# A change to a kernel

A Trainium2 kernel in raw Bass. Each change is traced through the code before it is run; then its result is given, and at the end why.

## The inputs

From the reference program:

~~~python
D_MODEL = 1024
BATCH = 1
SEQ = 1024
DEPTH = 1
MEM_LEN = 256
GROUP_WIDTH = 384
MIX_WIDTH = 4 * GROUP_WIDTH
SSD_HEAD_DIM = 64
SSD_HEADS = GROUP_WIDTH // SSD_HEAD_DIM
SSD_GROUPS = 2
SSD_STATE = 128
SSD_CONV = 4
SSD_CHUNK = 128
SSD_CONV_CH = GROUP_WIDTH + 2 * SSD_GROUPS * SSD_STATE
DT_MIN = 0.001
DT_MAX = 0.1
SC_WIDTH = 3
ATT_HEAD_DIM = 64
ATT_HEADS = 6
ATT_WIDTH = ATT_HEADS * ATT_HEAD_DIM
DILATED_PATTERNS = ((128, 1), (512, 4), (2048, 16))
CF_KERNEL = 31
IN_SIZES = (GROUP_WIDTH, SSD_CONV_CH, SSD_HEADS,
            GROUP_WIDTH, GROUP_WIDTH, GROUP_WIDTH,
            ATT_WIDTH, ATT_WIDTH, ATT_WIDTH,
            GROUP_WIDTH, GROUP_WIDTH)
N_IN = 6 * GROUP_WIDTH + SSD_CONV_CH + SSD_HEADS + 3 * ATT_WIDTH
CA_HEADS = 4
CA_HEAD_DIM = D_MODEL // CA_HEADS
N_EXPERT_GROUPS = 4
EXPERTS_PER_GROUP = 8
N_EXPERTS = N_EXPERT_GROUPS * EXPERTS_PER_GROUP
TOP_K = 2
EXPERT_HIDDEN = D_MODEL // 2
MOE_BLOCK = 256
RMS_EPS = 1e-6
LN_EPS = 1e-5
~~~

The reference program's inputs, by name, type and shape:

~~~text
x: float32 [1, 1024, 1024]
mem: float32 [1, 256, 1024]
norm_mix: float32 [1, 1024]
w_in: float32 [1, 1024, 4358]
ssd_conv_w: float32 [1, 4, 896]
ssd_conv_b: float32 [1, 896]
ssd_dt_bias: float32 [1, 6]
ssd_a_log: float32 [1, 6]
ssd_d: float32 [1, 6]
ssd_norm: float32 [1, 384]
sc_conv_w: float32 [1, 3, 384]
attn_q_norm: float32 [1, 64]
attn_k_norm: float32 [1, 64]
cf_conv_w: float32 [1, 31, 384]
cf_conv_b: float32 [1, 384]
cf_ln_g: float32 [1, 384]
cf_ln_b: float32 [1, 384]
w_out: float32 [1, 1536, 1024]
norm_ca: float32 [1, 1024]
norm_mem: float32 [1, 1024]
ca_wq: float32 [1, 1024, 1024]
ca_wkv: float32 [1, 1024, 2048]
ca_q_norm: float32 [1, 256]
ca_k_norm: float32 [1, 256]
ca_wo: float32 [1, 1024, 1024]
norm_ffn: float32 [1, 1024]
router_group_w: float32 [1, 1024, 4]
router_group_b: float32 [1, 4]
router_expert_w: float32 [1, 1024, 32]
router_expert_b: float32 [1, 32]
exp_w_gate: float32 [1, 32, 1024, 512]
exp_w_up: float32 [1, 32, 1024, 512]
exp_w_down: float32 [1, 32, 512, 1024]
~~~

## The kernel

This version passes the check below. Parts that the changes do not touch are left out, as marked.

~~~python
from collections import namedtuple
from contextlib import ExitStack
import numpy as np
import concourse.bass as bass
import concourse.mybir as mybir
from concourse.alu_op_type import AluOpType as ALU
F32 = mybir.dt.float32
I32 = mybir.dt.int32
ACT = mybir.ActivationFunctionType
LN_EXP = "natural_log_exp_and_others"
AX = mybir.AxisListType.X
ds = bass.ds
P = 128
D = 1024
SEQ = 1024
MEM = 256
KD = D // P
NT = SEQ // P
GW = 384
GT = GW // P
HEADS = 6
SSD_NG = 2
HD = 64
XBC_T = 7
# ... lines 25 to 27 left out
NE = NG * EPG
# ... lines 29 to 55 left out
AT_QT, AT_KT, AT_V, AT_Z, AT_DT = 10240, 13312, 16384, 19456, 22528
AT_B = 22592
ARENA = 53100
def done(t, m=1, n=None):
    return (t + 2) * m + (m if n is None else n + 1)
class Env:
    pass
def bc(ap, shape):
    return ap.to_broadcast(shape)
def cut(ap, t):
    return ap[:, ds(t, 1), :].rearrange("p o n -> p (o n)")
# ... lines 67 to 83 left out
def phase_tokens(nc, e):
    A = e.A
    HT = A(AT_HT, KD, SEQ)
    QT, KT = A(AT_QT, GT, SEQ), A(AT_KT, GT, SEQ)
    V, Z, DT = A(AT_V, NT, GW), A(AT_Z, NT, GW), A(AT_DT, NT, HEADS)
    at = AT_B
    W = A(at, KD, TOK_COLS); at += KD * TOK_COLS
# ... lines 91 to 93 left out
    Y = [A(at + 1536 * p, 1536) for p in (0, 1)]; at += 3072
# ... lines 95 to 101 left out
    e.feat_ld = e.sems("feat_ld", "w_ld0 w_ld1 w_ld2")
    assert at + 64 <= ARENA - 3 * D
    S = e.sems("tok", "const_ld par_ld row_ld w_ld0 w_ld1 w_ld2 x_ld0 x_ld1 tab_init tab_st r_ready h_ready T_psum hT_ready ht_copied "
# ... lines 105 to 111 left out
    with nc.Block() as block:
        @block.sync
        def _(sp):
# ... lines 115 to 122 left out
            with sp.Fori(1, half) as i:
                for p in (0, 1):
                    t = 2 * i + p
                    sp.wait_ge(S.h_ready, done(t - 2))
                    sp.dma_start(X[p], e.d.x[ds(t * P, P), :]).then_inc(x_ld[p], 16)
# ... lines 128 to 134 left out
        def _(g):
# ... lines 136 to 142 left out
            with g.Fori(0, half) as i:
                for p in (0, 1):
                    t = 2 * i + p
                    g.wait_ge(S.hT_ready, done(t))
                    g.tensor_copy(HT[:, :, ds(t * P, P)], HC[p]).then_inc(S.ht_copied, 1)
        @block.scalar
        def _(act):
            def rms(p, n):
# ... lines 151 to 153 left out
                rstd(act, rs[:, p:p + 1], ss[:, p:p + 1], D, e.eps_rms).then_inc(S.r_ready, 1)
            def body(i, p, last):
                t = 2 * i + p
                if not last:
                    rms(1 - p, 16 * i + 16 * (p + 1))
                act.wait_ge(S.qk_psum, done(t - 2))
                for n in range(3):
                    act.wait_ge(S.proj_psum, done(t, 3, n))
                    act.activation(Y[p][:, 512 * n:512 * n + 512], PP[n], ACT.Copy).then_inc(S.y_ready, 1)
                act.drain()
                act.wait_ge(S.qss_ready, done(t))
                rstd(act, qr, qss, HD, e.eps_rms).then_inc(S.qr_ready, 1)
                act.activation(cut(Z, t), Y[p][:, 3 * GW:4 * GW], ACT.Copy)
                act.activation(cut(V, t), Y[p][:, 2 * GW:3 * GW], ACT.Copy)
                act.drain()
# ... lines 169 to 179 left out
            def transposes(p, t):
                pe.wait_ge(S.h_ready, done(t))
                pe.wait_ge(S.hT_ready, done(t - 1))
                for k in range(KD):
                    ins = pe.transpose(PH[:, k * P:(k + 1) * P], H[p][:, k * P:(k + 1) * P], e.ident)
                ins.then_inc(S.T_psum, 1)
            def body(i, p, last, first=False):
                t = 2 * i + p
                pe.wait_ge(S.hT_ready, done(t))
                for n in range(3):
                    if first:
                        pe.wait_ge((S.w_ld0, S.w_ld1, S.w_ld2)[n], 16)
                    pe.wait_ge(S.y_ready, done(t - 1, 3, n))
                    for k in range(KD):
                        ins = pe.matmul(PP[n], HC[p][:, k, :], W[:, k, 512 * n:512 * n + 512], start=k == 0, stop=k == KD - 1)
                    ins.then_inc(S.proj_psum, 1)
                pe.wait_ge(S.dt_done, done(t - 1))
                for k in range(KD):
                    ins = pe.matmul(PDT, HC[p][:, k, :], W[:, k, 4 * GW:TOK_COLS], start=k == 0, stop=k == KD - 1)
                ins.then_inc(S.dt_psum, 1)
                if not last:
                    transposes(1 - p, t + 1)
                pe.wait_ge(S.qn_ready, done(t))
                pe.wait_ge(S.qk_done, done(t - 1))
                for k in range(2 * GT):
                    ins = pe.transpose(PQK[:, k * P:(k + 1) * P], Y[p][:, k * P:(k + 1) * P], e.ident)
                ins.then_inc(S.qk_psum, 1)
# ... lines 207 to 217 left out
        def _(v):
            def scale_h(p, t):
                v.wait_ge(S.r_ready, done(t))
                v.wait_ge(S.T_psum, done(t - 2))
                v.tensor_scalar(H[p], X[p], rs[:, p:p + 1], None, ALU.mult).then_inc(S.h_ready, 1)
            def evac_h(p, t):
# ... lines 224 to 226 left out
                v.tensor_tensor(HC[p], PH.rearrange("p (k n) -> p k n", n=P),
                                bc(e.pcol("g_mix", KD).unsqueeze(2), [P, KD, P]), ALU.mult).then_inc(S.hT_ready, 1)
            def body(i, p, last):
                t = 2 * i + p
                if not last:
                    scale_h(1 - p, t + 1)
                v.wait_ge(S.y_ready, done(t, 3, 1))
                v.tensor_tensor(SQ, Y[p][:, 0:2 * GW], Y[p][:, 0:2 * GW], ALU.mult)
                v.drain()
                v.tensor_reduce(qss, SQ.rearrange("p (h n) -> p h n", n=HD), AX, ALU.add).then_inc(S.qss_ready, 1)
                v.wait_ge(S.qr_ready, done(t))
                newton(v, qr, qss, qt, HD)
                yq = Y[p][:, 0:2 * GW].rearrange("p (h n) -> p h n", n=HD)
                v.tensor_tensor(yq, yq, bc(qr.unsqueeze(2), [P, 12, HD]), ALU.mult).then_inc(S.qn_ready, 1)
                if not last:
                    evac_h(1 - p, t + 1)
                v.wait_ge(S.dt_psum, done(t))
                v.tensor_tensor(cut(DT, t), PDT, e.rowp("dt_b", HEADS), ALU.add).then_inc(S.dt_done, 1)
                v.wait_ge(S.qk_psum, done(t))
                for n, (T, g) in enumerate(((QT, "att_q"), (KT, "att_k"))):
                    ins = v.tensor_scalar(T[:, :, ds(t * P, P)], PQK[:, n * GW:(n + 1) * GW].rearrange("p (k n) -> p k n", n=P),
                                          e.pcol(g, 1), None, ALU.mult)
                ins.then_inc(S.qk_done, 1)
                v.drain()
# ... lines 251 to 263 left out
def phase_features(nc, e):
    A = e.A
    HT, Z = A(AT_HT, KD, SEQ), A(AT_Z, NT, GW)
    at = AT_B
    UP = A(at, GT, SEQ + 32); at += GT * (SEQ + 32)
    U2 = A(e.at_U2, GT, SEQ); YSC = A(e.at_YSC, GT, SEQ); XBC = A(e.at_XBC, XBC_T, SEQ)
    at = e.at_XBC + XBC_T * SEQ
    W = e.W_feat
# ... lines 272 to 279 left out
    S = e.sems("feat", "pads f_psum f_evac u_ready sc_done acc_ready silu_done")
    w_ld = e.feat_ld
    with nc.Block() as block:
        @block.sync
        def _(sp):
            def load(n, j):
                sp.wait_ge(S.f_psum, n + 1)
                sp.dma_start(W[j].rearrange("p k n -> p (k n)"), e.d.w_feat[ds(n, 1)].rearrange("o p n -> p (o n)")).then_inc(w_ld[j], 16)
# ... lines 288 to 298 left out
        def _(g):
# ... lines 300 to 304 left out
            g.sem_inc(S.pads, 1)
# ... lines 306 to 326 left out
        def _(act):
# ... lines 328 to 343 left out
            def xbc(m, i, j):
# ... lines 345 to 347 left out
                act.activation(cut(XBC, m) if not isinstance(m, int) else XBC[:, m, :], AC[j], ACT.Silu).then_inc(S.silu_done, 1)
# ... lines 349 to 355 left out
        def _(v):
# ... lines 357 to 365 left out
            def gate(c):
                v.wait_ge(S.f_evac, 2 * c + 4)
                v.tensor_tensor(UP[:, ds(c, 1), CFP:CFP + SEQ].rearrange("p o n -> p (o n)"), AS, EG, ALU.mult).then_inc(S.u_ready, 1)
# ... lines 369 to 378 left out
            def short(c):
# ... lines 380 to 385 left out
                v.tensor_tensor(cut(YSC, c), cut(YSC, c), SCT, ALU.mult).then_inc(S.sc_done, 1)
# ... lines 387 to 389 left out
            with v.Fori(1, GT) as c:
# ... lines 391 to 397 left out
            with v.Fori(0, XBC_T // 2) as i:
# ... lines 399 to 401 left out
def phase_ssd(nc, e):
    A = e.A
    XBC = A(e.at_XBC, XBC_T, SEQ)
    Z, DT = A(AT_Z, NT, GW), A(AT_DT, NT, HEADS)
    Y_T = A(e.at_CAT_SSD, GT, SEQ)
    at = e.at_XBC + XBC_T * SEQ
    XC = [A(at + 896 * p, XBC_T, P) for p in (0, 1)]; at += 1792
    XB = A(at, 640); at += 640
    RD = A(at, HEADS, P); at += 768
    EX = A(at, HEADS, P); at += 768
    MT = A(at, HEADS, P); at += 768
    CB = A(at, SSD_NG, P); at += 256
    XDT = A(at, HEADS, HD); at += GW
    XDD = A(at, HEADS, HD); at += GW
    Y = A(at, HEADS, HD); at += GW
    T2 = A(at, HEADS, HD); at += GW
    YN = A(at, GW); at += GW
    ST = A(at, HEADS, HD); at += GW
    TS = A(at, NT, HEADS); at += 48
    DA = A(at, NT, HEADS); at += 48
    AN = A(at, HEADS); at += 8
    CS = A(at, 3, HEADS); at += 24
    ssy, ry = A(at, 1), A(at + 1, 1); at += 2
    assert at <= ARENA
    S = e.sems("ssd", "dt_abs dt_exp dt_one dt_ln a_exp da_ready xc_ready tr_psum xb_ready rd_ready cb_psum cb_read d_psum d_exp "
               "cs_exp mt_ready xdt_ready xdd_ready y_psum yo_psum st_psum y_read st_ready ss_ready r_ready yn_ready yT_psum yT_done")
    PTR = e.PS[:, 0:2, :].rearrange("p a b -> p (a b)")[:, 0:640]
    PYT = e.PS[:, 1, P:P + GW]
    PCB = e.PS[:, 2, 0:SSD_NG * P]
    PCS = e.PS[:, 7, GW:GW + 3 * HEADS]
    PDD = e.PS[:, 3:5, 0:GW]
    PY, PYO, PST = e.PS[:, 5, 0:GW], e.PS[:, 6, 0:GW], e.PS[:, 7, 0:GW]
    JG = HEADS // SSD_NG
    JW = JG * HD
    with nc.Block() as block:
# ... lines 437 to 440 left out
        def _(g):
            prime(g, S.xc_ready)
            with g.Fori(0, NT // 2) as i:
                for p in (0, 1):
                    c = 2 * i + p
                    g.wait_ge(S.st_psum, done(c - 2))
                    g.tensor_copy(XC[p], XBC[:, :, ds(c * P, P)]).then_inc(S.xc_ready, 1)
        @block.scalar
        def _(act):
            act.preload_act_table_set(LN_EXP)
            act.wait_ge(S.dt_abs, 1)
            act.activation(TS, TS, ACT.Exp, scale=-1.0).then_inc(S.dt_exp, 1)
            act.activation(AN, e.rowp("a_log", HEADS), ACT.Exp).then_inc(S.a_exp, 1)
            act.wait_ge(S.dt_one, 1)
            act.activation(TS, TS, ACT.Ln).then_inc(S.dt_ln, 1)
            prime(act, S.xb_ready, S.d_exp, S.cs_exp, S.r_ready)
            with act.Fori(0, NT) as c:
                act.wait_ge(S.tr_psum, done(c))
                act.wait_ge(S.y_read, done(c - 1))
                act.wait_ge(S.st_psum, done(c - 1))
                act.activation(XB, PTR, ACT.Copy).then_inc(S.xb_ready, 1)
                act.wait_ge(S.cb_psum, done(c))
                act.activation(CS.rearrange("p a h -> p (a h)"), PCS, ACT.Exp).then_inc(S.cs_exp, 1)
                act.wait_ge(S.d_psum, done(c))
                act.wait_ge(S.mt_ready, done(c - 1))
                act.activation(EX.rearrange("p (a h) n -> p a (h n)", a=2), PDD, ACT.Exp).then_inc(S.d_exp, 1)
                act.wait_ge(S.ss_ready, done(c))
                rstd(act, ry, ssy, GW, e.eps_rms).then_inc(S.r_ready, 1)
# ... lines 469 to 512 stand in the diff
            v.drain()
            v.tensor_tensor(TS, TS, DT, ALU.max).then_inc(S.dt_abs, 1)
            v.wait_ge(S.dt_exp, 1)
            v.tensor_scalar(TS, TS, 1.0, None, ALU.add).then_inc(S.dt_one, 1)
            v.wait_ge(S.dt_ln, 1)
            v.tensor_scalar(DT, DT, 0.0, None, ALU.max)
            v.drain()
            v.tensor_tensor(DT, DT, TS, ALU.add)
            v.wait_ge(S.a_exp, 1)
            v.tensor_scalar(AN, AN, -1.0, None, ALU.mult)
            v.memset(ST, 0.0)
            v.drain()
            v.tensor_tensor(DA, DT, bc(AN.unsqueeze(1), [P, NT, HEADS]), ALU.mult)
# ... lines 526 to 535 stand in the diff
                v.tensor_tensor(XDT, xs, per_head(cut(DT, c), HD), ALU.mult).then_inc(S.xdt_ready, 1)
                v.drain()
                v.wait_ge(S.d_exp, done(c))
# ... lines 539 to 544 stand in the diff
                v.wait_ge(S.yo_psum, done(c))
                v.tensor_tensor(Y, PYO.rearrange("p (h n) -> p h n", n=HD), per_head(CS[:, 0, :], HD), ALU.mult)
                v.tensor_tensor(T2, xs, per_head(e.rowp("ssd_d", HEADS), HD), ALU.mult)
                v.drain()
                v.wait_ge(S.y_psum, done(c))
                v.tensor_tensor(Y, Y, PY.rearrange("p (h n) -> p h n", n=HD), ALU.add)
                v.drain()
                v.tensor_tensor(Y, Y, T2, ALU.add).then_inc(S.y_read, 1)
                v.tensor_tensor(ST, ST, per_head(CS[:, 2, :], HD), ALU.mult)
                v.drain()
                v.wait_ge(S.st_psum, done(c))
                v.tensor_tensor(ST, ST, PST.rearrange("p (h n) -> p h n", n=HD), ALU.add).then_inc(S.st_ready, 1)
                y = Y.rearrange("p h n -> p (h n)")
                v.tensor_tensor(y, y, cut(Z, c), ALU.mult)
                v.drain()
# ... lines 560 to 570 stand in the diff
    at = e.at_XBC
    ATT = A(at, NT, GW); at += NT * GW
    QP = A(at, SEQ); at += SEQ
    KP = A(at, SEQ); at += SEQ
    VP = A(at, NT, P); at += SEQ
# ... lines 576 to 584 stand in the diff
    NS = 2 * NT
    e.ATT = ATT
    with nc.Block() as block:
        @block.sync
        def _(sp):
            pass
# ... lines 591 to 602 stand in the diff
                h, i, p = s // NT, s % NT, s % 2
                g = NS * j + s
                pe.wait_ge(S.m_ready, done(g - 2))
                rows = slice(h * HD, (h + 1) * HD)
                n = (i + 1) * P
                for a in range(0, n, 512):
                    b = min(n, a + 512)
                    ins = pe.matmul(PSS[p][:, a:b], QP[rows, i * P:(i + 1) * P], KP[rows, a:b], start=True, stop=True)
                ins.then_inc(S.s_psum, 1)
            def transposes(j, s):
                i, p = s % NT, s % 2
                g = NS * j + s
                pe.wait_ge(S.p_ready, done(g))
                pe.wait_ge(S.pt_ready, done(g - 1))
                for k in range(i + 1):
                    ins = pe.transpose(PTT[:, k * P:(k + 1) * P], PR[p][:, k * P:(k + 1) * P], e.ident)
                ins.then_inc(S.t_psum, 1)
            def values(j, s):
# ... lines 621 to 640 stand in the diff
                i, p = s % NT, s % 2
                g = NS * j + s
                n = (i + 1) * P
                v.wait_ge(S.s_psum, done(g))
                v.wait_ge(S.p_ready, done(g - 2))
                v.sem_inc(S.settled, 1)
                v.tensor_tensor_reduce(SM[p][:, 0:n], PSS[p][:, 0:n], e.mask[:, SEQ - n:SEQ], 1.0, -BIG, ALU.add, ALU.max, mx[:, p:p + 1])
                v.drain()
                v.tensor_scalar(mx[:, p:p + 1], mx[:, p:p + 1], -1.0, None, ALU.mult).then_inc(S.m_ready, 1)
            def output(j, s):
# ... lines 651 to 667 stand in the diff
            def probs(j, s):
                i, p = s % NT, s % 2
                g = NS * j + s
                n = (i + 1) * P
                act.wait_ge(S.m_ready, done(g))
# ... lines 673 to 679 stand in the diff
                n = (i + 1) * P
                act.wait_ge(S.t_psum, done(g))
                act.wait_ge(S.o_psum, done(g - 2))
# ... lines 683 to 693 stand in the diff
    CF = A(e.at_CAT_CF, GT, SEQ)
    AT_T = A(e.at_CAT_ATT, GT, SEQ)
    ATT = e.ATT
    at = AT_QT
    XC = A(at, GT, SEQ); at += GT * SEQ
    SQ = A(at, GT, SEQ); at += GT * SEQ
    R = A(at, SEQ); at += SEQ
    assert at <= AT_Z
    e.W_out = A(e.at_XBC + NT * GW, len(e.CAT) * GT, D)
    e.XI = [A(e.at_work_out + D * p, D) for p in (0, 1)]
    e.out_ld = e.sems("out_ld", "w_ld x_ld0 x_ld1")
    S = e.sems("cf", "mu_psum xc_ready sq_ready var_psum r_ready n_ready at_psum at_done")
    with nc.Block() as block:
        @block.sync
        def _(sp):
            sp.dma_start(e.W_out, e.d.w_out.rearrange("(k p) n -> p k n", p=P)).then_inc(e.out_ld.w_ld, 16)
            for p in (0, 1):
                sp.dma_start(e.XI[p], e.d.x[p * P:(p + 1) * P, :]).then_inc((e.out_ld.x_ld0, e.out_ld.x_ld1)[p], 16)
        @block.gpsimd
# ... lines 713 to 715 left out
        def _(pe):
            for h in range(2):
                for k in range(GT):
                    ins = pe.matmul(e.PS[:, h, :], e.ones, U2[:, k, 512 * h:512 * h + 512], start=k == 0, stop=k == GT - 1)
            ins.then_inc(S.mu_psum, 1)
            for t in range(NT):
# ... lines 722 to 724 left out
                for k in range(GT):
                    ins = pe.transpose(e.PS[:, q, k * P:(k + 1) * P], ATT[:, t, k * P:(k + 1) * P], e.ident)
                ins.then_inc(S.at_psum, 1)
            pe.wait_ge(S.sq_ready, 1)
            for h in range(2):
                for k in range(GT):
                    ins = pe.matmul(e.PS[:, 2 + h, :], e.ones, SQ[:, k, 512 * h:512 * h + 512], start=k == 0, stop=k == GT - 1)
            ins.then_inc(S.var_psum, 1)
        @block.vector
        def _(v):
            v.wait_ge(S.mu_psum, 1)
            for k in range(GT):
                v.scalar_tensor_tensor(XC[:, k, :], e.pair(0), -1.0 / GW, U2[:, k, :], ALU.mult, ALU.add)
            v.drain()
            v.tensor_tensor(SQ, XC, XC, ALU.mult).then_inc(S.sq_ready, 1)
            v.wait_ge(S.r_ready, 1)
            v.tensor_tensor(XC, XC, bc(R.unsqueeze(1), [P, GT, SEQ]), ALU.mult)
            v.drain()
            v.sem_inc(S.n_ready, 1)
        @block.scalar
        def _(act):
            for t in range(NT):
                act.wait_ge(S.at_psum, t + 1)
                act.activation(AT_T[:, :, t * P:(t + 1) * P], e.PS[:, 4 + t % 4, 0:GW].rearrange("p (k n) -> p k n", n=P), ACT.Copy).then_inc(S.at_done, 1)
            act.wait_ge(S.var_psum, 1)
            rstd(act, R, e.pair(1), GW, e.eps_ln).then_inc(S.r_ready, 1)
            act.wait_ge(S.n_ready, 1)
            act.preload_act_table(ACT.Silu)
            for k in range(GT):
                act.activation(CF[:, k, :], XC[:, k, :], ACT.Silu, scale=e.pcol("ln_g", GT)[:, k:k + 1], bias=e.pcol("ln_b", GT)[:, k:k + 1])
def phase_out(nc, e):
    A = e.A
# ... lines 757 to 759 left out
    W, XI = e.W_out, e.XI
    CC = [A(e.at_work_out + 2 * D + NC * P * p, NC, P) for p in (0, 1)]
    S = e.sems("out", "cc_ready o_psum x1_ready")
    x_ld = [e.out_ld.x_ld0, e.out_ld.x_ld1]
    e.W_mem, e.X_mem = A(e.at_ca, KD, 512), [A(e.at_X1 - 2 * D + D * p, D) for p in (0, 1)]
    e.mem_ld = e.sems("mem_ld", "x_ld w_ld0")
    with nc.Block() as block:
        @block.sync
        def _(sp):
# ... lines 769 to 771 left out
            with sp.Fori(1, NT // 2) as i:
                for p in (0, 1):
                    t = 2 * i + p
                    sp.wait_ge(S.x1_ready, done(t - 2))
                    sp.dma_start(XI[p], e.d.x[ds(t * P, P), :]).then_inc(x_ld[p], 16)
        @block.gpsimd
        def _(g):
            prime(g, (S.cc_ready, len(CAT)))
            with g.Fori(0, NT // 2) as i:
                for p in (0, 1):
                    t = 2 * i + p
                    g.wait_ge(S.o_psum, done(t - 2))
                    for n, c in enumerate(CAT):
                        g.tensor_copy(CC[p][:, n * GT:(n + 1) * GT, :], c[:, :, ds(t * P, P)]).then_inc(S.cc_ready, 1)
# ... lines 786 to 789 left out
        def _(pe):
            prime(pe, S.o_psum)
            pe.wait_ge(e.out_ld.w_ld, 16)
            with pe.Fori(0, NT // 2) as i:
                for p in (0, 1):
# ... lines 795 to 800 left out
                    ins.then_inc(S.o_psum, 1)
        @block.vector
        def _(v):
            prime(v, S.x1_ready)
            with v.Fori(0, NT // 2) as i:
                for p in (0, 1):
                    t = 2 * i + p
                    v.wait_ge(S.o_psum, done(t))
                    v.wait_ge(x_ld[p], 16 * i + 16)
                    v.tensor_tensor(cut(X1, t), e.pair(p), XI[p], ALU.add).then_inc(S.x1_ready, 1)
def phase_memory(nc, e):
    A = e.A
    KM, VM = A(e.at_KM, KD, MEM), A(e.at_VM, 2, D)
    at = ARENA - KD * (2 * D + NG + NE)
# ... lines 815 to 817 left out
    at = e.at_ca
    W, X = [e.W_mem, A(at + 4096, KD, 512)], e.X_mem; at += 8192
    H = [A(at + D * p, D) for p in (0, 1)]; at += 2 * D
    MT = A(at, KD, MEM); at += KD * MEM
# ... lines 822 to 826 left out
    S = e.sems("mem", "w_ld1 r_ready h_ready T_psum mT_ready kv_psum kv_out kss_ready kr_ready kn_ready kT_psum kT_done")
    w_ld = [e.mem_ld.w_ld0, S.w_ld1]
    e.ca_ld = e.sems("ca_ld", "wq_ld wo_ld wr_ld")
    with nc.Block() as block:
# ... lines 831 to 844 left out
        def _(act):
# ... lines 846 to 850 left out
            rstd(act, rs, ss, D, e.eps_rms).then_inc(S.r_ready, 1)
# ... lines 852 to 881 left out
        def _(v):
            v.wait_ge(S.r_ready, 1)
            for m in range(2):
                v.tensor_scalar(H[m], X[m], rs[:, m:m + 1], None, ALU.mult).then_inc(S.h_ready, 1)
            for m in range(2):
                v.wait_ge(S.T_psum, m + 1)
                v.tensor_tensor(MT[:, :, m * P:(m + 1) * P], e.pair(m).rearrange("p (k n) -> p k n", n=P),
                                bc(e.pcol("g_mem", KD).unsqueeze(2), [P, KD, P]), ALU.mult).then_inc(S.mT_ready, 1)
            v.wait_ge(S.kv_out, 4)
            for m in range(2):
# ... lines 892 to 898 left out
                v.tensor_tensor(kh, kh, bc(kr[m].unsqueeze(2), [P, CA_H, CA_D]), ALU.mult).then_inc(S.kn_ready, 1)
# ... lines 900 to 904 left out
def phase_cross(nc, e):
    A = e.A
# ... lines 907 to 909 left out
    at = e.at_ca
    H = A(at, D); at += D
    HT = A(at, KD, P); at += D
    Q = A(at, D); at += D
    SQ = A(at, D); at += D
    QT = A(at, KD, P); at += D
# ... lines 916 to 923 left out
    qs, qr, qt, mx, den = (A(at + 4 + 4 * n, 4) for n in range(5))
    assert at + 32 <= e.end_ca, at
    S = e.sems("ca", "settled r_ready h_ready hT_psum hT_ready qa_psum q_psum q_out qss_ready qr_ready qn_ready qT_psum qT_ready "
# ... lines 927 to 938 left out
    with nc.Block() as block:
        @block.sync
        def _(sp):
            with sp.Fori(0, NT // 2) as i:
                for p in (0, 1):
                    t = 2 * i + p
                    sp.wait_ge(S.h3_ready, done(t))
                    sp.dma_start(e.d.h3[ds(t * P, P), :], H3[p]).then_inc(h3_st[p], 16)
# ... lines 947 to 952 left out
        def _(act):
            def norm_h(t):
                act.wait_ge(S.h_ready, done(t - 1))
                act.sem_inc(S.settled, 1)
                act.activation(junk, cut(X1, t) if not isinstance(t, int) else X1[:, t, :], ACT.Square, accum_out=ss)
                act.drain()
                rstd(act, rs, ss, D, e.eps_rms).then_inc(S.r_ready, 1)
# ... lines 960 to 965 left out
            def exp(t):
                act.wait_ge(S.sm_ready, done(t))
                act.activation(PR, PR, ACT.Exp).then_inc(S.p_ready, 1)
# ... lines 969 to 977 left out
            def body(t, p, i, nxt, nxt2):
                act.wait_ge(S.pT_psum, done(t))
                act.activation(PT.rearrange("p k n -> p (k n)"), W_, ACT.Copy).then_inc(S.pT_ready, 1)
                if nxt:
                    act.wait_ge(S.qT_psum, done(t))
                    q_out(t + 1, 0)
                act.wait_ge(S.oT_psum, done(t))
                act.activation(OT.rearrange("p k n -> p (k n)"), T_, ACT.Copy).then_inc(S.oT_ready, 1)
                if nxt:
                    q_out(t + 1, 1)
                    q_norm(t + 1)
                if nxt2:
                    norm_h(t + 2)
                act.wait_ge(S.x_ready, done(t))
                act.sem_inc(S.settled, 1)
                act.activation(junk, cut(X1, t) if not isinstance(t, int) else X1[:, t, :], ACT.Square, accum_out=ss3)
                act.drain()
                rstd(act, rs3, ss3, D, e.eps_rms).then_inc(S.r3_ready, 1)
                if nxt:
                    exp(t + 1)
            steps(act, start, body)
        @block.tensor
        def _(pe):
            def transposes(out, src, sem):
                for k in range(KD):
                    ins = pe.transpose(out[:, k * P:(k + 1) * P], src[:, k * P:(k + 1) * P], e.ident)
                ins.then_inc(sem, 1)
# ... lines 1005 to 1016 left out
            def scores(t):
# ... lines 1018 to 1023 left out
                ins.then_inc(S.s_psum, 1)
# ... lines 1025 to 1036 left out
            def body(t, p, i, nxt, nxt2):
                pe.wait_ge(S.p_ready, done(t))
# ... lines 1039 to 1049 left out
                ins.then_inc(S.o_psum, 1)
# ... lines 1051 to 1129 left out
            def body(t, p, i, nxt, nxt2):
                denominators(t)
                v.wait_ge(S.o_psum, done(t))
                v.wait_ge(S.oT_psum, done(t - 1))
                v.tensor_tensor(heads(O), heads(S_), bc(den.unsqueeze(2), [P, CA_H, CA_D]), ALU.mult).then_inc(S.on_ready, 1)
                if nxt:
                    q_norm(t + 1)
                if nxt2:
                    scale_h(t + 2)
                v.drain()
                v.wait_ge(S.wo_psum, done(t))
                v.tensor_tensor(x(t), x(t), W_, ALU.add).then_inc(S.x_ready, 1)
                v.drain()
                if nxt:
                    q_gain(t + 1)
                v.drain()
                v.wait_ge(S.r3_ready, done(t))
                v.wait_ge(S.h3T_psum, done(t - 2))
                v.wait_ge(h3_st[p], 16 * i + 16)
                v.tensor_scalar(H3[p], x(t), rs3, None, ALU.mult).then_inc(S.h3_ready, 1)
                if nxt2:
                    gain_h(t + 2)
                v.wait_ge(S.h3T_psum, done(t))
                v.wait_ge(S.lg_psum, done(t - 1))
                gain(RT, T_, "g_ffn").then_inc(S.h3T_ready, 1)
                if nxt:
                    shift(t + 1)
                v.wait_ge(S.lg_psum, done(t))
                v.tensor_tensor(LG[:, t, :] if isinstance(t, int) else cut(LG, t), S_[:, 0:NG + NE], e.rowp("r_b", NG + NE), ALU.add).then_inc(S.lg_done, 1)
                v.drain()
            steps(v, start, body)
def phase_route(nc, e):
    A = e.A
    LG = A(e.at_LG, NT, NG + NE)
    at = e.at_ca
# ... lines 1165 to 1184 left out
    S = e.sems("route", "iota_done g_ready g_exp e_ready e_exp a_ready pos_psum row_ready tab_st cnt_psum")
    OV = A(e.at_over, 4, MAX_OVER + 1)
    assert at <= ARENA
    with nc.Block() as block:
# ... lines 1189 to 1226 left out
        def _(v):
# ... lines 1228 to 1234 left out
            def first(onehot, x, best, n, ranks, tmp):
# ... lines 1236 to 1322 left out
def phase_experts(nc, e):
    A = e.A
    W, at = e.W_exp, e.at_exp
    XT = [A(at + D * p, KD, P) for p in (0, 1)]; at += 2 * D
    E_ = A(at, EH); at += EH
    HID = [A(at + EH * p, EH) for p in (0, 1)]; at += 2 * EH
    HT = [A(at + EH * p, EH // P, P) for p in (0, 1)]; at += 2 * EH
    Y = [A(at + D * p, D) for p in (0, 1)]; at += 2 * D
    assert at <= ARENA, at
    at = AT_HT
    XG = [A(at + D * p, D) for p in (0, 1)]; at += 2 * D
    IX = A(at, NE, 4); at += NE * 4
# ... lines 1335 to 1339 left out
    S = e.sems("exp", "settled ig_ready is_ready ix_ld xg_ld0 xg_ld1 y_st0 y_st1 xT_psum xT_ready gu_psum g_silu gu_read "
               "hT_psum hT_ready y_psum y_out")
    wg_ld, wu_ld, wd_ld = e.exp_ld[0:2], e.exp_ld[2:4], e.exp_ld[4:6]
    xg_ld, y_st = (S.xg_ld0, S.xg_ld1), (S.y_st0, S.y_st1)
    PX, PY = e.pair(0), e.pair(3)
    PH = e.PS[:, 0, :]
    PGU = [(e.PS[:, 2 + 2 * p, :], e.PS[:, 3 + 2 * p, :]) for p in (0, 1)]
    last = NE // 2 - 1
# ... lines 1348 to 1355 left out
    with nc.Block() as block:
# ... lines 1357 to 1405 left out
        def _(act):
# ... lines 1407 to 1410 left out
            def y_out(x, p, stores):
                act.wait_ge(S.y_psum, done(x))
                if stores is not None:
                    act.wait_ge(y_st[p], stores)
                act.activation(Y[p], PY, ACT.Copy, scale=IX[:, ds(x, 1), 2:3].rearrange("p o n -> p (o n)")).then_inc(S.y_out, 1)
# ... lines 1416 to 1487 left out
def phase_overflow(nc, e):
    A = e.A
    b = e.exp
    W, XT, E_, HID, HT, Y, XG, IX = (b[k] for k in ("W", "XT", "E", "HID", "HT", "Y", "XG", "IX"))
    OV = A(e.at_over, 4, MAX_OVER + 1).bitcast(I32)
    PX, PY = e.pair(0), e.pair(3)
    G, U, PH = e.PS[:, 2, :], e.PS[:, 3, :], e.PS[:, 4, :]
    S = e.sems("over", "settled w_ld ix_ld xg_ld y_st xT_psum xT_ready gu_psum g_silu hid_ready hT_psum hT_ready y_psum y_out")
# ... lines 1496 to 1504 left out
            def body(n):
                x = sp.value_load(OV[0:1, 0, ds(n, 1)], min_val=0, max_val=NE - 1)
                sp.wait_ge(S.y_out, n + 1)
                for m, (src, w) in enumerate(((e.d.w_gate, EH), (e.d.w_up, EH), (e.d.w_down, D))):
                    sp.dma_start(W[m], src[ds(x, 1)].rearrange("o p (k n) -> p (o k) n", n=w)).then_inc(S.w_ld, 16)
# ... lines 1510 to 1512 left out
            def body(n):
                row = g.value_load(OV[0:1, 1, ds(n, 1)], min_val=0, max_val=NE * SEQ - P)
                g.wait_ge(S.y_out, n + 1)
                g.dma_start(IX.bitcast(I32), e.d.tab[ds(row, P), :]).then_inc(S.ix_ld, 16)
                g.wait_ge(S.ix_ld, 16 * n + 16)
                g.sem_inc(S.settled, 1)
                g.indirect_dma_start(out=XG, out_offset=None, in_=e.d.h3,
                                     in_offset=bass.IndirectOffsetOnAxis(ap=IX.bitcast(I32)[:, 0:1], axis=0)).then_inc(S.xg_ld, 16)
                g.wait_ge(S.y_out, n + 2)
                g.sem_inc(S.settled, 1)
                g.indirect_dma_start(out=e.d.yc, out_offset=bass.IndirectOffsetOnAxis(ap=IX.bitcast(I32)[:, 1:2], axis=0), in_=Y,
                                     in_offset=None, bounds_check=2 * SEQ - 1, oob_is_err=False).then_inc(S.y_st, 16)
                g.wait_ge(S.y_st, 16 * n + 16)
                g.sem_inc(S.settled, 1)
# ... lines 1527 to 1529 left out
            def body(n):
                act.wait_ge(S.gu_psum, n + 1)
                act.activation(E_, G, ACT.Silu).then_inc(S.g_silu, 1)
                act.wait_ge(S.hT_psum, n + 1)
                act.activation(HT.rearrange("p k n -> p (k n)"), PH, ACT.Copy).then_inc(S.hT_ready, 1)
                act.wait_ge(S.y_psum, n + 1)
                act.activation(Y, PY, ACT.Copy, scale=IX[:, 2:3]).then_inc(S.y_out, 1)
# ... lines 1537 to 1540 left out
            def body(n):
                pe.wait_ge(S.xg_ld, 16 * n + 16)
                for k in range(KD):
                    ins = pe.transpose(PX[:, k * P:(k + 1) * P], XG[:, k * P:(k + 1) * P], e.ident)
                ins.then_inc(S.xT_psum, 1)
                pe.wait_ge(S.xT_ready, n + 1)
                pe.wait_ge(S.w_ld, 48 * n + 48)
                for m, out in enumerate((G, U)):
                    for k in range(KD):
                        ins = pe.matmul(out, XT[:, k, :], W[m][:, k, :], start=k == 0, stop=k == KD - 1)
                ins.then_inc(S.gu_psum, 1)
                pe.wait_ge(S.hid_ready, n + 1)
                for k in range(EH // P):
                    ins = pe.transpose(PH[:, k * P:(k + 1) * P], HID[:, k * P:(k + 1) * P], e.ident)
                ins.then_inc(S.hT_psum, 1)
                pe.wait_ge(S.hT_ready, n + 1)
                for h in range(2):
                    for k in range(EH // P):
                        ins = pe.matmul(PY[:, 512 * h:512 * h + 512], HT[:, k, :], W[2][:, k, 512 * h:512 * h + 512], start=k == 0, stop=k == EH // P - 1)
                ins.then_inc(S.y_psum, 1)
# ... lines 1561 to 1563 left out
            def body(n):
                v.wait_ge(S.xT_psum, n + 1)
                v.tensor_tensor(XT, PX.rearrange("p (k n) -> p k n", n=P), bc(e.pcol("g_ffn", KD).unsqueeze(2), [P, KD, P]), ALU.mult).then_inc(S.xT_ready, 1)
                v.wait_ge(S.g_silu, n + 1)
                v.tensor_tensor(HID, E_, U, ALU.mult).then_inc(S.hid_ready, 1)
            loop(v, body)
def phase_final(nc, e):
    A = e.A
    X1 = A(e.at_X1, NT, D)
    at = e.at_ca
    YC = [A(at + 2 * D * p, 2, D) for p in (0, 1)]; at += 4 * D
    O = [A(at + D * p, D) for p in (0, 1)]
    S = e.sems("fin", "y_ld0 y_ld1 added out_st0 out_st1")
# ... lines 1577 to 1605 left out
            def body(t, p, loads):
                v.wait_ge(y_ld[p], loads)
                v.tensor_tensor(O[p], cut(X1, t), YC[p][:, 0, :], ALU.add)
                v.drain()
                v.tensor_tensor(O[p], O[p], YC[p][:, 1, :], ALU.add).then_inc(S.added, 1)
# ... lines 1611 to 1616 left out
def build(nc, d):
# ... lines 1618 to 1620 left out
    with ctx:
        e.arena = ctx.enter_context(nc.sbuf_tensor("arena", [P, ARENA], F32))
        e.PS = ctx.enter_context(nc.psum_tensor("psum", [P, 8, 512], F32))
        def A(at, *shape):
            n = int(np.prod(shape))
            ap = e.arena[:, at:at + n]
            if len(shape) == 2:
                ap = ap.rearrange("p (a b) -> p a b", a=shape[0])
            elif len(shape) == 3:
                ap = ap.rearrange("p (a b c) -> p a b c", a=shape[0], b=shape[1])
            return ap
        def sems(phase, names):
            s = namedtuple(phase, names)(*[nc.alloc_semaphore(f"{phase}_{n}") for n in names.split()])
            e.used += list(s)
            return s
        e.A, e.sems = A, sems
        e.pair = lambda n: e.PS[:, 2 * n:2 * n + 2, :].rearrange("p a b -> p (a b)")
        e.ident, e.tri_le, e.tri_gt, e.ones, e.tri_lt = (A(AT_CONST + P * n, P) for n in range(5))
        e.mask = A(AT_CONST + 5 * P, SEQ)
        e.par, e.row = A(AT_PAR, NPAR), A(AT_ROW, NROW)
        e.pcol = lambda n, w: e.par[:, PC[n]:PC[n] + w]
# ... lines 1642 to 1709 left out
~~~

## The check

Each version is built for the chip and then run in the instruction-level simulator with its race detector on. The run must end, and the outputs must be finite and agree with the reference within bounds. A version can fail by a data race, a semaphore race, a deadlock, NaN or inf, wrong values, a read of memory that it has not written, or a refusal by the build. The simulator fills memory that was never written with NaN and refuses most reads of bytes that still belong to an earlier tile.

## Change 1, to the kernel above

~~~diff
--- before.py
+++ after.py
@@ -469,44 +469,54 @@
         @block.tensor
         def _(pe):
             prime(pe, S.tr_psum, S.cb_psum, S.d_psum, S.y_psum, S.yo_psum, S.st_psum, S.yT_psum)
-            with pe.Fori(0, NT // 2) as i:
+            def y_transposed(c, last=False):
+                pe.wait_ge(S.yn_ready, done(c))
+                pe.wait_ge(S.yT_done, done(c - 1))
+                if not last:
+                    pe.wait_ge(S.xb_ready, done(c + 1))
+                for k in range(GT):
+                    ins = pe.transpose(PYT[:, k * P:(k + 1) * P], YN[:, k * P:(k + 1) * P], e.ident)
+                ins.then_inc(S.yT_psum, 1)
+            def body(c, p, first):
+                pe.wait_ge(S.xc_ready, done(c))
+                pe.wait_ge(S.xb_ready, done(c - 1))
+                pe.wait_ge(S.yT_done, done(c - 2))
+                for k in range(5):
+                    ins = pe.transpose(PTR[:, k * P:(k + 1) * P], XC[p][:, k, :], e.ident)
+                ins.then_inc(S.tr_psum, 1)
+                pe.wait_ge(S.cb_read, done(c - 1))
+                pe.wait_ge(S.st_ready, done(c - 1))
+                for g in range(SSD_NG):
+                    pe.matmul(PCB[:, g * P:(g + 1) * P], XC[p][:, 3 + g, :], XC[p][:, 5 + g, :], start=True, stop=True)
+                for n, m in enumerate((e.tri_le, e.tri_gt, e.ones)):
+                    ins = pe.matmul(PCS[:, n * HEADS:(n + 1) * HEADS], m, cut(DA, c), start=True, stop=True)
+                ins.then_inc(S.cb_psum, 1)
+                pe.wait_ge(S.rd_ready, done(c))
+                pe.wait_ge(S.d_exp, done(c - 1))
+                for n in range(2):
+                    ins = pe.matmul(PDD[:, n, :], e.tri_gt, RD[:, 3 * n:3 * n + 3, :].rearrange("p h n -> p (h n)"), start=True, stop=True)
+                ins.then_inc(S.d_psum, 1)
+                if not first:
+                    y_transposed(c - 1)
+                pe.wait_ge(S.y_read, done(c - 1))
+                for g in range(SSD_NG):
+                    ins = pe.matmul(PYO[:, g * JW:(g + 1) * JW], XC[p][:, 5 + g, :], ST[:, g * JG:(g + 1) * JG, :].rearrange("p h n -> p (h n)"), start=True, stop=True)
+                ins.then_inc(S.yo_psum, 1)
+                pe.wait_ge(S.mt_ready, done(c))
+                pe.wait_ge(S.xdt_ready, done(c))
+                for h in range(HEADS):
+                    ins = pe.matmul(PY[:, h * HD:(h + 1) * HD], MT[:, h, :], XDT[:, h, :], start=True, stop=True)
+                ins.then_inc(S.y_psum, 1)
+                pe.wait_ge(S.xdd_ready, done(c))
+                for g in range(SSD_NG):
+                    ins = pe.matmul(PST[:, g * JW:(g + 1) * JW], XB[:, GW + g * P:GW + (g + 1) * P], XDD[:, g * JG:(g + 1) * JG, :].rearrange("p h n -> p (h n)"), start=True, stop=True)
+                ins.then_inc(S.st_psum, 1)
+            body(0, 0, True)
+            body(1, 1, False)
+            with pe.Fori(1, NT // 2) as i:
                 for p in (0, 1):
-                    c = 2 * i + p
-                    pe.wait_ge(S.xc_ready, done(c))
-                    pe.wait_ge(S.xb_ready, done(c - 1))
-                    pe.wait_ge(S.yT_done, done(c - 1))
-                    for k in range(5):
-                        ins = pe.transpose(PTR[:, k * P:(k + 1) * P], XC[p][:, k, :], e.ident)
-                    ins.then_inc(S.tr_psum, 1)
-                    pe.wait_ge(S.cb_read, done(c - 1))
-                    pe.wait_ge(S.st_ready, done(c - 1))
-                    for g in range(SSD_NG):
-                        pe.matmul(PCB[:, g * P:(g + 1) * P], XC[p][:, 3 + g, :], XC[p][:, 5 + g, :], start=True, stop=True)
-                    for n, m in enumerate((e.tri_le, e.tri_gt, e.ones)):
-                        ins = pe.matmul(PCS[:, n * HEADS:(n + 1) * HEADS], m, cut(DA, c), start=True, stop=True)
-                    ins.then_inc(S.cb_psum, 1)
-                    pe.wait_ge(S.rd_ready, done(c))
-                    pe.wait_ge(S.d_exp, done(c - 1))
-                    for n in range(2):
-                        ins = pe.matmul(PDD[:, n, :], e.tri_gt, RD[:, 3 * n:3 * n + 3, :].rearrange("p h n -> p (h n)"), start=True, stop=True)
-                    ins.then_inc(S.d_psum, 1)
-                    pe.wait_ge(S.y_read, done(c - 1))
-                    for g in range(SSD_NG):
-                        ins = pe.matmul(PYO[:, g * JW:(g + 1) * JW], XC[p][:, 5 + g, :], ST[:, g * JG:(g + 1) * JG, :].rearrange("p h n -> p (h n)"), start=True, stop=True)
-                    ins.then_inc(S.yo_psum, 1)
-                    pe.wait_ge(S.mt_ready, done(c))
-                    pe.wait_ge(S.xdt_ready, done(c))
-                    for h in range(HEADS):
-                        ins = pe.matmul(PY[:, h * HD:(h + 1) * HD], MT[:, h, :], XDT[:, h, :], start=True, stop=True)
-                    ins.then_inc(S.y_psum, 1)
-                    pe.wait_ge(S.xdd_ready, done(c))
-                    for g in range(SSD_NG):
-                        ins = pe.matmul(PST[:, g * JW:(g + 1) * JW], XB[:, GW + g * P:GW + (g + 1) * P], XDD[:, g * JG:(g + 1) * JG, :].rearrange("p h n -> p (h n)"), start=True, stop=True)
-                    ins.then_inc(S.st_psum, 1)
-                    pe.wait_ge(S.yn_ready, done(c))
-                    for k in range(GT):
-                        ins = pe.transpose(PYT[:, k * P:(k + 1) * P], YN[:, k * P:(k + 1) * P], e.ident)
-                    ins.then_inc(S.yT_psum, 1)
+                    body(2 * i + p, p, False)
+            y_transposed(NT - 1, True)
         @block.vector
         def _(v):
             v.tensor_scalar(TS, DT, -1.0, None, ALU.mult)
@@ -526,10 +536,18 @@
             v.drain()
             prime(v, S.rd_ready, S.cb_read, S.mt_ready, S.xdt_ready, S.xdd_ready, S.y_read, S.st_ready, S.ss_ready, S.yn_ready, S.yT_done)
             per_head = lambda ap, n: bc(ap.unsqueeze(2), [P, HEADS, n])
-            with v.Fori(0, NT) as c:
+            def y_normed(c):
+                v.wait_ge(S.r_ready, done(c))
+                v.tensor_scalar(YN, Y.rearrange("p h n -> p (h n)"), ry, None, ALU.mult).then_inc(S.yn_ready, 1)
+            def y_out(c):
+                v.wait_ge(S.yT_psum, done(c))
+                v.tensor_tensor(Y_T[:, :, ds(c * P, P)], PYT.rearrange("p (k n) -> p k n", n=P), bc(e.pcol("ssd_g", GT).unsqueeze(2), [P, GT, P]), ALU.mult).then_inc(S.yT_done, 1)
+            def body(c, first):
                 v.tensor_tensor(RD, bc(e.tri_le.unsqueeze(1), [P, HEADS, P]), per_head(cut(DA, c), P), ALU.mult).then_inc(S.rd_ready, 1)
                 v.wait_ge(S.cb_psum, done(c))
                 v.tensor_tensor(CB, PCB.rearrange("p (g n) -> p g n", n=P), bc(e.tri_le.unsqueeze(1), [P, SSD_NG, P]), ALU.mult).then_inc(S.cb_read, 1)
+                if not first:
+                    y_normed(c - 1)
                 xs = XB[:, 0:GW].rearrange("p (h n) -> p h n", n=HD)
                 v.wait_ge(S.xb_ready, done(c))
                 v.wait_ge(S.y_psum, done(c - 1))
@@ -539,6 +557,8 @@
                 for g in range(SSD_NG):
                     ins = v.tensor_tensor(MT[:, g * JG:(g + 1) * JG, :], EX[:, g * JG:(g + 1) * JG, :], bc(CB[:, g:g + 1, :], [P, JG, P]), ALU.mult)
                 ins.then_inc(S.mt_ready, 1)
+                if not first:
+                    y_out(c - 1)
                 v.wait_ge(S.cs_exp, done(c))
                 v.wait_ge(S.st_psum, done(c - 1))
                 v.tensor_tensor(XDD, XDT, per_head(CS[:, 1, :], HD), ALU.mult).then_inc(S.xdd_ready, 1)
@@ -560,11 +580,11 @@
                 v.wait_ge(S.yT_psum, done(c - 1))
                 v.tensor_tensor_reduce(YN, y, y, 1.0, 0.0, ALU.mult, ALU.add, ssy).then_inc(S.ss_ready, 1)
                 v.drain()
-                v.wait_ge(S.r_ready, done(c))
-                v.tensor_scalar(YN, y, ry, None, ALU.mult).then_inc(S.yn_ready, 1)
-                v.wait_ge(S.yT_psum, done(c))
-                v.tensor_tensor(Y_T[:, :, ds(c * P, P)], PYT.rearrange("p (k n) -> p k n", n=P), bc(e.pcol("ssd_g", GT).unsqueeze(2), [P, GT, P]), ALU.mult).then_inc(S.yT_done, 1)
-                v.drain()
+            body(0, True)
+            with v.Fori(1, NT) as c:
+                body(c, False)
+            y_normed(NT - 1)
+            y_out(NT - 1)
 def phase_attention(nc, e):
     A = e.A
     QT, KT, V = A(AT_QT, GT, SEQ), A(AT_KT, GT, SEQ), A(AT_V, NT, GW)
@@ -576,9 +596,9 @@
     SM = [A(at + SEQ * p, SEQ) for p in (0, 1)]; at += 2 * SEQ
     PR = [A(at + SEQ * p, SEQ) for p in (0, 1)]; at += 2 * SEQ
     PT = [A(at + SEQ * p, SEQ) for p in (0, 1)]; at += 2 * SEQ
-    mx = A(at, 2); den = A(at + 2, 4); rden = A(at + 6, 2); at += 8
+    mx = A(at, 2); den = A(at + 2, 8); rden = A(at + 10, 2); at += 12
     assert at <= ARENA
-    S = e.sems("att", "settled qkv_ready s_psum m_ready p_ready t_psum pt_ready o_psum o_read")
+    S = e.sems("att", "settled qk_ready v_ready s_psum m_ready p_ready t_psum pt_ready o_psum o_read")
     PSS = [e.pair(0), e.pair(1)]
     PTT = e.pair(2)
     PO = [e.PS[:, 6, 0:HD], e.PS[:, 7, 0:HD]]
@@ -591,12 +611,11 @@
         @block.gpsimd
         def _(g):
             with g.Fori(0, HEADS // 2) as j:
+                g.wait_ge(S.s_psum, NS * j + 2)
+                g.tensor_copy(QP, cut(QT, j)).then_inc(S.qk_ready, 1)
+                g.tensor_copy(KP, cut(KT, j)).then_inc(S.qk_ready, 1)
                 g.wait_ge(S.o_psum, NS * j + 2)
-                g.tensor_copy(QP, cut(QT, j))
-                g.tensor_copy(KP, cut(KT, j))
-                g.tensor_copy(VP, V[:, :, ds(j * P, P)])
-                g.drain()
-                g.sem_inc(S.qkv_ready, 1)
+                g.tensor_copy(VP, V[:, :, ds(j * P, P)]).then_inc(S.v_ready, 1)
         @block.tensor
         def _(pe):
             def scores(j, s):
@@ -621,20 +640,22 @@
                 h, i, p = s // NT, s % NT, s % 2
                 g = NS * j + s
                 pe.wait_ge(S.pt_ready, done(g))
-                pe.wait_ge(S.o_read, g + 3)
+                pe.wait_ge(S.o_read, g + 7)
                 for k in range(i + 1):
                     ins = pe.matmul(PO[p], PT[p][:, k * P:(k + 1) * P], VP[:, k, h * HD:(h + 1) * HD], start=k == 0, stop=k == i)
                 ins.then_inc(S.o_psum, 1)
             prime(pe, S.s_psum, S.t_psum, S.o_psum)
             with pe.Fori(0, HEADS // 2) as j:
-                pe.wait_ge(S.qkv_ready, j + 1)
-                for s in range(NS + 2):
+                pe.wait_ge(S.qk_ready, 2 * j + 2)
+                for s in range(NS + 3):
                     if s < NS:
                         scores(j, s)
-                    if 0 <= s - 1 < NS:
-                        transposes(j, s - 1)
-                    if s >= 2:
-                        values(j, s - 2)
+                    if 0 <= s - 2 < NS:
+                        transposes(j, s - 2)
+                    if s == 3:
+                        pe.wait_ge(S.v_ready, j + 1)
+                    if s >= 3:
+                        values(j, s - 3)
         @block.vector
         def _(v):
             def maximum(j, s):
@@ -651,17 +672,17 @@
                 h, i, p = s // NT, s % NT, s % 2
                 g = NS * j + s
                 v.wait_ge(S.o_psum, done(g))
-                v.reciprocal(rden[:, p:p + 1], den[:, s % 4:s % 4 + 1])
+                v.reciprocal(rden[:, p:p + 1], den[:, s % 8:s % 8 + 1])
                 v.drain()
                 v.tensor_scalar(ATT[:, i, ds(j * P + h * HD, HD)], PO[p], rden[:, p:p + 1], None, ALU.mult).then_inc(S.o_read, 1)
             prime(v, S.m_ready)
-            v.sem_inc(S.o_read, 4)
+            v.sem_inc(S.o_read, 8)
             with v.Fori(0, HEADS // 2) as j:
-                for s in range(NS + 3):
+                for s in range(NS + 4):
                     if s < NS:
                         maximum(j, s)
-                    if s >= 3:
-                        output(j, s - 3)
+                    if s >= 4:
+                        output(j, s - 4)
                 v.drain()
         @block.scalar
         def _(act):
@@ -673,7 +694,7 @@
                 act.wait_ge(S.t_psum, done(g - 2))
                 act.wait_ge(S.o_read, g + 1)
                 act.activation(PR[p][:, 0:n], SM[p][:, 0:n], ACT.Exp, bias=mx[:, p:p + 1],
-                               accum_out=den[:, s % 4:s % 4 + 1]).then_inc(S.p_ready, 1)
+                               accum_out=den[:, s % 8:s % 8 + 1]).then_inc(S.p_ready, 1)
             def copy_out(j, s):
                 i, p = s % NT, s % 2
                 g = NS * j + s
@@ -683,11 +704,11 @@
                 act.activation(PT[p][:, 0:n], PTT[:, 0:n], ACT.Copy).then_inc(S.pt_ready, 1)
             prime(act, S.p_ready, S.pt_ready)
             with act.Fori(0, HEADS // 2) as j:
-                for s in range(NS + 1):
+                for s in range(NS + 2):
                     if s < NS:
                         probs(j, s)
-                    if s >= 1:
-                        copy_out(j, s - 1)
+                    if s >= 2:
+                        copy_out(j, s - 2)
 def phase_norm_cf(nc, e):
     A = e.A
     U2 = A(e.at_U2, GT, SEQ)
~~~

### Trace

1. Hunks, in order.
- PE in `phase_ssd`: the chunk body becomes `body(c, p, first)`. The YN transposes move into `y_transposed(c - 1)`, run inside body c after `d_psum`, with a new wait on `xb_ready`. The PTR gate drops from `yT_done(c-1)` to `yT_done(c-2)`. Chunks 0 and 1 are peeled, and chunk 7's transpose follows the loop. PTR covers bank 0 and columns 0-127 of bank 1; PYT is columns 128-511 of bank 1.
- Vector in `phase_ssd` (three hunks): `y_normed(c-1)` goes after `cb_read`, `y_out(c-1)` after `mt_ready`; the tail and its drain are removed, chunk 0 is peeled, chunk 7 is finished after the loop.
- Attention space and semaphores: `den` goes from 4 to 8 columns, `qkv_ready` splits into `qk_ready` and `v_ready`.
- GpSimd: QP/KP wait for `s_psum`, VP for `o_psum`; drain removed.
- PE: transposes lag by 2, values by 3; `o_read` threshold becomes `g + 7`.
- Vector: output lags by 4, initial `o_read` is 8, `den[s % 8]`.
- Scalar: `den[s % 8]`, `copy_out` lags by 2.

2. Counts. `done(t)` is t+3, so a primed semaphore starts at 2 (`done(-1)` = 2) and `done(c)` means completion of chunk c. The body of `prime` is left out, but its names and `done` agree on 2.

3. Does moving PYT(c-1) behind PTR(c) collide in bank 1? Body c writes PTR after `yT_done(c-2)`, so the vector read of PYT(c-2) is over, and after `xb_ready(c-1)`, so scalar's PTR(c-1) read is over. PYT(c-1) is then written after `pe.wait_ge(S.xb_ready, done(c + 1))`, which with argument c-1 is `xb_ready(c)`: scalar has read PTR(c). Trip 0: no PYT. Trip 1: thresholds `yT_done` 2 (prime), `xb_ready` 4. Trip 4: PTR needs `yT_done` 5, meaning chunk 2; PYT(3) needs `yT_done` 5 and `xb_ready` 7. Scalar's PTR read and vector's PYT read cannot meet either: `y_out(c-1)` follows `yT_psum(c-1)`, which follows `xb_ready(c)`, and the next PTR write needs `yT_done(c-1)`. After the loop chunk 7 skips `xb_ready(8)`, which would never come; PTR(7) was already covered by the transpose of chunk 6. The Trainium skill's PSUM page wants engines kept apart by bank and quadrant; these waits do so. Each transpose is overwritten whole, so cleared written-bits cost nothing.

4. Are Y, YN, `ssy` and `ry` still alive when used a chunk later? Y(c-1) is finished by `v.tensor_tensor(y, y, cut(Z, c), ALU.mult)` and a drain. Its next writer is the PYO product in body c, later on vector than `y_normed(c-1)`, with the drain after XDT between. YN scratch from `tensor_tensor_reduce` in c-1 is drained before `y_normed(c-1)` overwrites it. PE reads YN(c-1) after `yn_ready(c-1)`; the scratch write in c waits `yT_psum(c-1)`. Scalar rewrites `ry` for c only after `ss_ready(c)`, which comes after `y_normed(c-1)` and several drains. `ssy` is rewritten after `r_ready(c-1)`. Closed.

5. What did the removed tail waits protect otherwise? RD(c) is overwritten after `d_exp(c-1)`, waited in the previous body, so PE finished RD(c-1). CB(c) is read by MT after the drain following XDT. XDT and MT wait `y_psum(c-1)`; XDD waits `st_psum(c-1)`. XB(c) waits `y_read(c-1)` and `st_psum(c-1)`. PCS and PST share bank 7: PE writes PCS(c) after `st_ready(c-1)`, and PST(c) after `xdd_ready(c)`, itself after `cs_exp(c)`. The last instruction in body c before the next is followed by a drain. XC is refilled at `st_psum(c-2)`, and `y_transposed` does not read XC.

6. Can the SSD order cycle? For c=1, vector passes RD(1); PE completes `tr_psum(1)`, `cb_psum(1)` and `d_psum(1)` from `st_ready(0)`, `xb_ready(0)` and `rd_ready(1)`. Vector waits `r_ready(0)`, given by scalar after `ss_ready(0)`. Then PE has `yn_ready(0)` and `xb_ready(1)`, the latter from `tr_psum(1)`, `y_read(0)`, `st_psum(0)`. Vector produces MT(1) after `d_exp(1)`, which needs no transpose of Y, then waits `yT_psum(0)`, already due. PE goes on to `yo_psum`, while `xdd_ready(1)` follows `y_out(0)`. No back edge. Last: vector `y_normed(7)`, PE threshold `yn_ready` 10 and `yT_done` 9 (chunk 6, done in body 7), vector `y_out(7)`. Addresses run 0..6 times 128 in the loop and 896 last, within 1024. `cut` and `ds` with Python integers take the same slice form.

7. Space: from `e.at_XBC` attention uses 3072+3072+6144+12 = 12300 words. SSD from the same base uses 7168+1792+640+2304+256+2304+130 = 14594 and asserts the same limit. The four extra words fit and stay inside a region SSD already overwrote.

8. Is QP/KP refilled too early? Only `scores` reads them. Pair j waits for `s_psum` 16j+2: 2, 18, 34, i.e. all scores of earlier pairs. PE waits `qk_ready` 2, 4, 6, both copies each time; the next pair's increments cannot come before PE's scores. VP waits `o_psum` 2, 18, 34, all earlier values finished, and PE waits `v_ready` 1, 2, 3 at s=3 before the first `values`. Each increment rides on its copy; the GPSIMD page has completion mean landed writes on all eight cores, so the missing drain is no loss. The copies do not feed one another. QT, KT, V are SBUF, so GpSimd may read them.

9. `o_read` starts at 8. Values g reuse `PO[p]` of g-2: 8+(g-2)+1 = g+7, matching. Probabilities g reuse `den` of g-8: 8+(g-8)+1 = g+1, the unchanged wait. NS=16 is a multiple of 8, so slots continue across pairs. For g=8, threshold 9 means output 0 has read slot 0; for g=47, 48 means output 39.

10. Do the longer lags overrun the two-slot buffers or deadlock? At step g, PE runs S(g), T(g-2), V(g-3); scalar P(g), C(g-2); vector M(g), O(g-4). P(g) overwrites PR after T(g-2), which comes after S(g) and needs P(g-2), C(g-3), both from earlier scalar steps. C(g-2) needs T(g-2) and V(g-4), from PE step g-1. V(g-3) needs C(g-3), scalar step g-1, and O(g-5), vector step g-1. M(g) needs S(g), P(g-2). O(g-4) needs V(g-4). PTT is guarded by `pt_ready(g-1)`, PT by `o_psum(g-2)`, PSS by `m_ready(g-2)`, SM and `mx` by `p_ready(g-2)`. All point backward.

11. Ends: PE s=18 gives V(15), s=17 gives T(15); scalar s=17 gives C(15); vector s=19 gives O(15). At the pair boundary, P(16) needs T(14) and `o_read` 17, output 8. PE waits `qk_ready` 4, needing GpSimd to have finished VP for pair 0, due from prime. No cycle.

12. Nothing found fails. The riskiest new access is the PYT(c-1) write into bank 1 while PTR(c) sits there; `pe.wait_ge(S.xb_ready, done(c + 1))` and `yT_done(c - 2)` close it. Residual doubt lies in left-out helper bodies. A pass is forecast.

Verdict before the run: it passes the check (chance of passing: 90 in 100).

### Result

The version passed the check.

## Why change 1 passed

A near version failed with a data race:

~~~text
PsumBankConflict: PSUM bank conflict (core 0): PE WRITE(psum) and the earlier Activation READ(psum) both use PSUM bank 1, partitions 0-31, and nothing orders them: the earlier instruction is Activation instruction #119 and engine PE is only synchronized with Activation instructions through #118.
Prior Instruction I-2090 : ACT Activation wait:S[ssd_st_psum]>=R[Activation_tmp_2086] out=[dt.float32@arena_set+40864:[[53100, 128], [1, 640]]] in=[dt.float32@psum_set:[[4096, 128], [1, 640]], 0, 1, 0] func=ActivationFunctionType.Copy  update:S[ssd_xb_ready]++1
[cut]
~~~

From that version to this one:

~~~diff
--- before.py
+++ after.py
@@ -470,7 +470,9 @@
         def _(pe):
             prime(pe, S.tr_psum, S.cb_psum, S.d_psum, S.y_psum, S.yo_psum, S.st_psum, S.yT_psum)
-            def y_transposed(c):
+            def y_transposed(c, last=False):
                 pe.wait_ge(S.yn_ready, done(c))
                 pe.wait_ge(S.yT_done, done(c - 1))
+                if not last:
+                    pe.wait_ge(S.xb_ready, done(c + 1))
                 for k in range(GT):
                     ins = pe.transpose(PYT[:, k * P:(k + 1) * P], YN[:, k * P:(k + 1) * P], e.ident)
@@ -479,4 +481,5 @@
                 pe.wait_ge(S.xc_ready, done(c))
                 pe.wait_ge(S.xb_ready, done(c - 1))
+                pe.wait_ge(S.yT_done, done(c - 2))
                 for k in range(5):
                     ins = pe.transpose(PTR[:, k * P:(k + 1) * P], XC[p][:, k, :], e.ident)
@@ -514,5 +517,5 @@
                 for p in (0, 1):
                     body(2 * i + p, p, False)
-            y_transposed(NT - 1)
+            y_transposed(NT - 1, True)
         @block.vector
         def _(v):
~~~

The change can break most easily in PSUM bank 1. `PTR` fills bank 0 and columns 0-127 of bank 1; `PYT` fills columns 128-511 of the same bank. In the kernel before the change PE wrote `PYT` for chunk c after `yn_ready` of c. Vector reaches that only after its own `v.wait_ge(S.xb_ready, done(c))`, so scalar's read of `PTR` was already over. After the change, `y_transposed(c - 1)` runs inside body c, and `yn_ready` of c-1 can come before scalar has copied `PTR` of c into `XB`.

The line that closes this is `pe.wait_ge(S.xb_ready, done(c + 1))`. With argument c-1 it waits for chunk c's copy. The near version lacked it, and its message names that pair: the Activation Copy with the 640-column PSUM input that increments `ssd_xb_ready`, and a later PE write to bank 1. The PE instruction is cut, but in this phase PE writes bank 1 only through `PTR` and `PYT`. The near version's `PTR` write for the next chunk already waits for that copy's `xb_ready`, so the unordered write is the `PYT` transpose. The other added wait, `yT_done` of c-2, orders `PTR` against vector's read of `PYT` and does not touch this pair. Chunk 7 passes `True`, because `done(8)` is 11 and `xb_ready` ends at 10.

The deciding rule is on the Trainium skill's PSUM page: two engines must be kept apart by bank and quadrant, even at disjoint columns. The message agrees. A simulator pass proves nothing about collisions on the chip; not run there.

The trace in hindsight. The forecast was right. Step 3 decided it: it named the shared bank 1 and closed PE's `PYT` write against scalar's `PTR` read by `xb_ready(c)`, the pair the near version's message points to. Recounted: trip 1 waits for `xb_ready` 4, trip 4 for 7; `o_read` threshold g+7 equals 8+(g-2)+1; attention takes 12300 words against 14594 for SSD. Step 2 rested on the left-out body of `prime`, as its text says; the pass supports the starting value 2 in the simulator. The doubt in step 12 about left-out helpers is settled for this check only.

To carry over. When a PSUM write is moved to another place in a software pipeline, list every other tile in its bank and check that each other engine's access to that bank is still ordered with it, since the old order may have come only through the waits left behind.
